# A change to a kernel

A Trainium2 kernel in Tile. Each change is traced through the code before it is run; then its result is given, and at the end why.

## The inputs

From the reference program:

~~~python
D_MODEL = 2048
BATCH = 1
SEQ = 512
DEPTH = 1
HEAD_DIM = 64
N_HEADS_SWA = 16
N_KV_SWA = 4
N_HEADS_SB = 16
WINDOW = 128
BLOCK = 128
MEM_LEN = 256
N_HEADS_MEM = 4
HEAD_DIM_MEM = D_MODEL // N_HEADS_MEM
D_SWA = N_HEADS_SWA * HEAD_DIM
D_KV_SWA = N_KV_SWA * HEAD_DIM
D_SB = N_HEADS_SB * HEAD_DIM
D_MIX = D_SWA + D_SB
D_IN = D_SWA + 2 * D_KV_SWA + 3 * D_SB
D_FF = -(-8 * D_MODEL // (3 * 256)) * 256
ALPHA = (2.0 * DEPTH) ** 0.25
BETA = (8.0 * DEPTH) ** -0.25
LN_EPS = 1e-5
RMS_EPS = 1e-6
kernel_name = "hymba_swa_sink_stickbreak_deepnorm_layer"
_first_inputs = setup_inputs
_narrow_inputs = setup_inputs
~~~

The reference program's inputs, by name, type and shape:

~~~text
x: float32 [1, 512, 2048]
mem: float32 [1, 256, 2048]
w_in: float32 [1, 2048, 4608]
sinks: float32 [1, 16]
g_swa: float32 [1, 1024]
g_sb: float32 [1, 1024]
w_o: float32 [1, 2048, 2048]
ln1_g: float32 [1, 2048]
ln1_b: float32 [1, 2048]
w_q_mem: float32 [1, 2048, 2048]
w_kv_mem: float32 [1, 2048, 4096]
w_o_mem: float32 [1, 2048, 2048]
ln2_g: float32 [1, 2048]
ln2_b: float32 [1, 2048]
w_gate_up: float32 [1, 2048, 11264]
w_down: float32 [1, 5632, 2048]
ln3_g: float32 [1, 2048]
ln3_b: float32 [1, 2048]
~~~

## The kernel

This version passes the check below. Parts that the changes do not touch are left out, as marked.

~~~python
from contextlib import ExitStack
import numpy as np
import concourse.bass as bass
import concourse.tile as tile
from concourse import mybir
from concourse._compat import with_exitstack
F32 = mybir.dt.float32
F32R = mybir.dt.float32r
AF = mybir.ActivationFunctionType
ALU = mybir.AluOpType
AX = mybir.AxisListType
P = 128
S = 512
D = 2048
NCH = D // P
NT = S // P
M = 256
FF = 5632
NFT = FF // P
ALPHA = 2.0 ** 0.25
LN_EPS = 1e-5
RMS_EPS = 1e-6
MEM_SCALE = 512.0 ** -0.5
FF_CHUNKS = [6, 6, 5, 3, 2]
LAG = 2
SIDE = 2
SIDE2 = 2
SIDE3 = 2
AHEAD = 2
HALVED = 2
def a_head(j, half):
    return 4 * (2 * (j // 4) + half) + j % 4
@with_exitstack
def layer(ctx, tc, io, out):
# ... lines 35 to 37 left out
    PS = bass.MemoryType.PSUM
    const = ctx.enter_context(tc.tile_pool(name="const", bufs=1))
    px = ctx.enter_context(tc.tile_pool(name="px", bufs=4))
    pm = ctx.enter_context(tc.tile_pool(name="pm", bufs=14))
    pt = ctx.enter_context(tc.tile_pool(name="pt", bufs=2))
    pg = ctx.enter_context(tc.tile_pool(name="pg", bufs=4))
    pw = ctx.enter_context(tc.tile_pool(name="pw", bufs=3))
    sm = ctx.enter_context(tc.tile_pool(name="sm", bufs=2))
    ps = ctx.enter_context(tc.tile_pool(name="ps", bufs=1, space=PS))
    dram = ctx.enter_context(tc.tile_pool(name="dram", bufs=1, space=bass.MemoryType.DRAM))
    def xtile(half, shape, name, dt=F32R):
        return px.tile(shape, dt, tag=f"x{half}", name=name)
    def mtile(shape, name, dt=F32R):
        return pm.tile(shape, dt, tag="m", name=name)
    def ttile(role, shape, name, dt=F32):
        return pt.tile(shape, dt, tag=f"t{role}", name=name)
    def gtile(shape, name, dt=F32):
        return pg.tile(shape, dt, tag="g", name=name)
    def otile(name):
        return sm.tile([P, 512], F32, tag="o", name=name, bufs=4)
    def f32(ap):
        return ap.bitcast(F32)
    def ps_z(name):
        return ps.tile([P, 2, 512], F32, tag="z", name=name, bufs=2)
    def ps_lin(name):
        return ps.tile([P, 512], F32, tag="lin", name=name, bufs=2)
    def ps_tr(name):
        return ps.tile([P, 512], F32, tag="tr", name=name)
    def ps_av(name):
        return ps.tile([P, 512], F32, tag="av", name=name)
    def four_banks(i, name):
        if i % 2 == 0:
            a, b = ps_z(f"{name}a"), ps_z(f"{name}b")
            return [a[:, 0], b[:, 0], a[:, 1], b[:, 1]]
        return [ps_lin(f"{name}a"), ps_lin(f"{name}b"), ps_tr(f"{name}c"), ps_av(f"{name}d")]
    def split(hi, lo, src):
        nc.scalar.copy(hi, src)
        return nc.vector.tensor_tensor(lo, src, f32(hi), op=ALU.subtract)
    def urgent(f, *args, **kw):
        with tc.high_priority():
            f(*args, **kw)
    def stage(src, name, parts=1):
        st = pw.tile([P, 1024], F32, tag="ws", name=f"{name}s")
        for i in range(parts):
            sl = cs(i, 1024 // parts)
            nc.sync.dma_start(st[:, sl], src[:, sl])
        return st
    def unit(src, name, parts=1):
        st = stage(src, name, parts)
        hi = pw.tile([P, 1024], F32R, tag="wh", name=f"{name}h")
        lo = pw.tile([P, 1024], F32R, tag="wl", name=f"{name}l")
        for i in range(parts):
            sl = cs(i, 1024 // parts)
            latest[0] = split(hi[:, sl], lo[:, sl], st[:, sl]).ins
        return hi, lo
    latest = [None]
    def mm3(acc, lhs, rhs, first, last):
        lh, ll = lhs
        rh, rl = rhs
        nc.tensor.matmul(acc, lh, rh, start=first, stop=False)
        nc.tensor.matmul(acc, lh, rl, start=False, stop=False)
        nc.tensor.matmul(acc, ll, rh, start=False, stop=last)
    def at(pair, *idx):
        return pair[0][idx], pair[1][idx]
    ALL = slice(None)
    def cs(i, w):
        return slice(i * w, (i + 1) * w)
    nc.scalar.preload_act_table_set("natural_log_exp_and_others")
    ident = const.tile([P, P], F32, name="ident")
    dmt = const.tile([P, 2, 256], F32, name="dmt")
    bd = const.tile([P, P], F32R, name="bd")
    nsink = const.tile([P, 16], F32, name="nsink")
    gq = const.tile([P, 16], F32, name="gq")
    ones = const.tile([P, 1], F32, name="ones")
    nc.gpsimd.memset(ones, 1.0)
    def load_consts():
        bdf = otile("bdf")[:, :P]
        snk = otile("snk")[:, :16]
        nc.sync.dma_start(ident, io["ident"])
        nc.sync.dma_start(dmt, io["dmt"])
        nc.sync.dma_start(bdf, io["bd"])
        nc.vector.tensor_copy(bd, bdf)
        nc.sync.dma_start(snk, io["sinks"].partition_broadcast(P))
        nc.vector.tensor_scalar_mul(nsink, snk, -1.0)
        nc.sync.dma_start(gq, io["g_mix"])
    xh = [xtile(i // 2, [P, 4, 512], f"xh{i}") for i in range(4)]
    xl = [xtile(i // 2, [P, 4, 512], f"xl{i}") for i in range(4)]
    def xc(c):
        return xh[c // 4][:, c % 4], xl[c // 4][:, c % 4]
    vb = [(mtile([P, 1024], f"vbh{t}"), mtile([P, 1024], f"vbl{t}")) for t in range(NT)]
    va = (mtile([P, NT, 256], "vah"), mtile([P, NT, 256], "val"))
    for nb in range(2):
        acc = four_banks(nb, f"v{nb}")
# ... lines 131 to 145 left out
    acc = four_banks(0, "va")
# ... lines 147 to 157 left out
        acc = ps_lin(f"pj{name}")
# ... lines 159 to 164 left out
        hl = gtile([P, 2, 512], name, F32R)
# ... lines 166 to 173 left out
    def load_mem():
        mh = [xtile(0, [P, 8, M], f"mh{i}") for i in range(2)]
        ml = [xtile(0, [P, 8, M], f"ml{i}") for i in range(2)]
        for u in range(4):
            st = stage(io["memT"][u], f"mem{u}").rearrange("p (c n) -> p c n", c=4)
            sl = slice((u % 2) * 4, (u % 2) * 4 + 4)
            split(mh[u // 2][:, sl], ml[u // 2][:, sl], st)
        mem["c"] = lambda c: (mh[c // 8][:, c % 8], ml[c // 8][:, c % 8])
    def mem_project(src, name, dst):
        mc = mem["c"]
        for o in range(16):
            acc = ps_lin(f"{name}p{o}")
            for u in range(2):
                w = unit(src[o, u], f"w{name}{o}_{u}")
                for c in range(8):
                    mm3(acc[:, :M], at(w, ALL, cs(c, P)), mc(8 * u + c), u == 0 and c == 0, u == 1 and c == 7)
                    if c % 2 == 1 and (c < 7 or u < 1):
                        yield
            urgent(split, *dst(o), acc[:, :M])
            yield
    def mem_values():
        load_mem()
        th = [xtile(1, [P, 8, M], f"mvh{i}") for i in range(2)]
        tl = [xtile(1, [P, 8, M], f"mvl{i}") for i in range(2)]
        mem["v"] = lambda c: (th[c // 8][:, c % 8], tl[c // 8][:, c % 8])
        yield from mem_project(io["w_mv"], "mv", mem["v"])
    mix_d = dram.tile([8, P, 1024], F32, name="mix_d")
    class Head:
        def __init__(self, i):
            self.i = i
            self.o = None
        def take(self, av, st):
            if self.o is None:
                self.o = otile(f"o{self.i}")
            oo = self.o[:, cs(st, 256)].rearrange("p (b n) -> p b n", b=2)
            a3 = av.rearrange("p (b n) -> p b n", b=2)
            nc.scalar.copy(oo[0:64], a3[0:64, :, 0:128])
            nc.vector.tensor_copy(oo[64:128], a3[64:128, :, 128:256])
            if st == 1:
                o, i = self.o, self.i
                self.v, self.r = otile(f"v{i}"), otile(f"r{i}")
                self.sq = mtile([P, 2, 512], f"sq{i}")
                nc.scalar.activation(self.sq[:, 0], o, AF.Square)
                nc.vector.tensor_tensor(self.v, o, o, op=ALU.mult)
                nc.vector.tensor_tensor(self.sq[:, 1], self.v, f32(self.sq[:, 0]), op=ALU.subtract)
        def norm(self):
            o, i, v, r, sq = self.o, self.i, self.v, self.r, self.sq
            ms = ps_tr(f"ms{i}")
            nc.tensor.matmul(ms, bd, sq[:, 0], start=True, stop=False)
            nc.tensor.matmul(ms, bd, sq[:, 1], start=False, stop=True)
            nc.vector.tensor_scalar_add(v, ms, RMS_EPS)
            nc.scalar.activation(r, v, AF.Ln)
            nc.scalar.activation(r, r, AF.Exp, scale=-0.5)
            nc.vector.tensor_tensor(v, v, r, op=ALU.mult)
            nc.vector.tensor_tensor(v, v, r, op=ALU.mult)
            nc.vector.tensor_scalar(v, v, -0.5, 1.5, op0=ALU.mult, op1=ALU.add)
            nc.vector.tensor_tensor(r, r, v, op=ALU.mult)
            nc.vector.scalar_tensor_tensor(o, o, gq[:, i:i + 1], r, op0=ALU.mult, op1=ALU.mult)
            nc.gpsimd.dma_start(mix_d[i // 2][:, cs(i % 2, 512)], o)
    class Stick:
        def __init__(self, p, n, head, avs):
            self.p, self.n, self.head, self.avs = p, n, head, avs
            self.needs = [("kb", p), ("qb", p)]
        def scores(self):
            p, n = self.p, self.n
            q, k = proj["qb", p], proj["kb", p]
            nk = (n + 1) * P
            z = ps_z(f"zb{p}_{n}")
            for h in range(2):
                r = cs(h, 64)
                mm3(z[:, h, :nk], at(q, r, cs(n, P)), at(k, r, slice(0, nk)), True, True)
            zz = z[:, :, :nk]
            dg = cs(n, P)
            nlt = ttile(0, [P, 2, 512], f"nl{p}_{n}")
            nl = nlt[:, :, :nk]
            a = mtile([P, 2, 512], f"a{p}_{n}", F32)
            nc.scalar.activation(nl, zz, AF.Abs)
            nc.scalar.activation(nl, nl, AF.Exp, scale=-1.0)
            nc.scalar.activation(nl, nl, AF.Ln, bias=1.0)
            nc.vector.scalar_tensor_tensor(nl, zz, 0.0, nl, op0=ALU.max, op1=ALU.add)
            nc.gpsimd.affine_select(out=nlt[:, :, dg], in_=nlt[:, :, dg], compare_op=ALU.is_gt, fill=0.0,
                                    base=0, channel_multiplier=1, pattern=[[0, 2], [-1, P]])
            for h in range(2):
                nc.vector.tensor_tensor_scan(a[:, h, :nk][:, ::-1], ones.to_broadcast([P, nk]),
                                             nlt[:, h, :nk][:, ::-1], 0.0, op0=ALU.mult, op1=ALU.add)
            nc.vector.tensor_tensor(a[:, :, :nk], zz, a[:, :, :nk], op=ALU.subtract)
            nc.scalar.activation(a[:, :, :nk], a[:, :, :nk], AF.Exp)
            nc.gpsimd.affine_select(out=a[:, :, dg], in_=a[:, :, dg], compare_op=ALU.is_gt, fill=0.0,
                                    base=0, channel_multiplier=1, pattern=[[0, 2], [-1, P]])
            self.a = a
        def parts(self):
            p, n = self.p, self.n
            def turn(kk):
                if kk == 0:
                    self.pth = ttile(2, [P, 1024], f"pbh{p}_{n}", F32R)
                    self.ptl = ttile(3, [P, 1024], f"pbl{p}_{n}", F32R)
                nn = min(2, n + 1 - kk)
                tr = ps_tr(f"trb{p}_{n}_{kk}")
                for i in range(nn):
                    for h in range(2):
                        nc.tensor.transpose(tr[:, cs(2 * i + h, P)], self.a[:, h, cs(kk + i, P)], ident)
                sl = slice(kk * 256, (kk + nn) * 256)
                urgent(split, self.pth[:, sl], self.ptl[:, sl], tr[:, :nn * 256])
            def values(kk):
                if kk == 0 and n % 2 == 0:
                    self.avs[n // 2] = ps_av(f"avb{p}_{n}")
                av = self.avs[n // 2]
                for kt in range(kk, min(kk + 2, n + 1)):
                    sl = slice(kt * 256, kt * 256 + 256)
                    mm3(av[:, cs(n % 2, 256)], at(vb[kt], ALL, cs(p, P)), (self.pth[:, sl], self.ptl[:, sl]),
                        kt == 0, kt == n)
                if n % 2 == 1 and kk + 2 >= n:
                    urgent(self.head.take, av, n // 2)
            kks = range(0, n + 1, 2)
            return [lambda kk=kk: turn(kk) for kk in kks] + [lambda kk=kk: values(kk) for kk in kks]
    class Window:
        def __init__(self, j, st, head):
            self.j, self.st, self.head = j, st, head
            self.needs = [("ka", j // 4), ("qa", j)]
        def scores(self):
            j, st = self.j, self.st
            q, k = proj["qa", j], proj["ka", j // 4]
            z = ps_z(f"za{j}_{st}")
            for h in range(2):
                r = cs(h, 64)
                for b in range(2):
                    n = 2 * st + b
                    k0 = max(n - 1, 0) * P
                    mm3(z[:, h, cs(b, 256)], at(q, r, cs(n, P)), at(k, r, slice(k0, k0 + 256)), True, True)
            s = mtile([P, 2, 512], f"sa{j}_{st}", F32)
            s4 = s.rearrange("p h (b n) -> p (h b) n", b=2)
            for h in range(2):
                dist = dmt if st == 0 else dmt[:, 1:2].to_broadcast([P, 2, 256])
                slope = 2.0 ** (-8.0 * (a_head(j, h) + 1) / 16)
                nc.vector.scalar_tensor_tensor(
                    s[:, h].rearrange("p (b n) -> p b n", b=2), dist, -float(np.float32(slope)),
                    z[:, h].rearrange("p (b n) -> p b n", b=2), op0=ALU.mult, op1=ALU.add)
            mx = sm.tile([P, 4], F32, tag="mx", name=f"mx{j}_{st}")
            nm = sm.tile([P, 4], F32, tag="nm", name=f"nm{j}_{st}")
            rs = sm.tile([P, 4], F32, tag="rs", name=f"rs{j}_{st}")
            mx2 = mx.rearrange("p (h b) -> p h b", b=2)
            nm2 = nm.rearrange("p (h b) -> p h b", b=2)
            nc.vector.tensor_reduce(mx, s4, axis=AX.X, op=ALU.max)
            nsk = nsink[:, 2 * j:2 * j + 2].unsqueeze(2).to_broadcast([P, 2, 2])
            nc.vector.scalar_tensor_tensor(nm2, mx2, -1.0, nsk, op0=ALU.mult, op1=ALU.min)
            for i in range(4):
                nc.scalar.activation(s4[:, i], s4[:, i], AF.Exp, bias=nm[:, i:i + 1], accum_out=rs[:, i:i + 1])
            nc.vector.tensor_tensor(mx2, nm2, nsk, op=ALU.subtract)
            nc.scalar.activation(mx, mx, AF.Exp)
            nc.vector.tensor_tensor(rs, rs, mx, op=ALU.add)
            nc.vector.reciprocal(rs, rs)
            nc.vector.tensor_tensor(s4, s4, rs.unsqueeze(2).to_broadcast([P, 4, 256]), op=ALU.mult)
            self.s = s
        def parts(self):
            j, st = self.j, self.st
            def kts(b):
                n = 2 * st + b
                return [0] if n == 0 else [n - 1, n]
            def turn(b):
                s = self.s
                if b == 0:
                    self.pth = ttile(2, [P, 1024], f"pah{j}_{st}", F32R)
                    self.ptl = ttile(3, [P, 1024], f"pal{j}_{st}", F32R)
                tr = ps_tr(f"tra{j}_{st}_{b}")
                for i in range(len(kts(b))):
                    for h in range(2):
                        nc.tensor.transpose(tr[:, cs(2 * i + h, P)], s[:, h, b * 256 + i * P:b * 256 + (i + 1) * P], ident)
                w = len(kts(b)) * 256
                urgent(split, self.pth[:, b * 512:b * 512 + w], self.ptl[:, b * 512:b * 512 + w], tr[:, :w])
            def values(b):
                if b == 0:
                    self.av = ps_av(f"ava{j}_{st}")
                ks = kts(b)
                for i, kt in enumerate(ks):
                    sl = slice(b * 512 + i * 256, b * 512 + i * 256 + 256)
                    mm3(self.av[:, cs(b, 256)], at(va, ALL, kt, cs(j // 4, P)), (self.pth[:, sl], self.ptl[:, sl]),
                        i == 0, i == len(ks) - 1)
                if b == 1:
                    urgent(self.head.take, self.av, st)
            return [lambda: turn(0), lambda: turn(1), lambda: values(0), lambda: values(1)]
    class Filler:
        def __init__(self):
            self.todo = []
            self.done = 0
        def add(self, gen):
            self.todo.append(gen)
        def run(self, n):
            while n > 0 and self.todo:
                try:
                    next(self.todo[0])
                    n -= 1
                    self.done += 1
                except StopIteration:
                    self.todo.pop(0)
        def until(self, key):
            while key not in proj:
                self.run(1)
        def drain(self):
            while self.todo:
                self.run(1)
# ... lines 374 to 390 left out
    for i in range(len(steps) + LAG + 2):
# ... lines 392 to 394 left out
        prev = i - LAG - 1
        if prev >= 0 and prev % 6 in (3, 5):
            pieces.insert(min(4, len(pieces)), steps[prev].head.norm)
        plan.append(pieces)
    for k in range(0, len(plan), 6):
        lo = max(k - 1, 0)
        window = plan[lo:k + 5]
        count = sum(len(pieces) for pieces in window)
        quanta = 64 if k in (0, 24) else 48
        base, n = fill.done, 0
        for i, pieces in enumerate(window, lo):
            for key in (steps[i].needs if i < len(steps) else []) + (steps[i + 1].needs if i + 1 < len(steps) else []):
                fill.until(key)
            for piece in pieces:
                piece()
                n += 1
                fill.run(base + quanta * n // count - fill.done)
    fill.drain()
    kts = [mtile([P, 4, M], f"kt{i}") if i % 4 == 1 else ttile({0: 0, 2: 2, 3: 3}[i % 4], [P, 4, M], f"kt{i}", F32R)
           for i in range(8)]
    def kt(c):
        return kts[c // 4][:, c % 4], kts[4 + c // 4][:, c % 4]
    mixh = [mtile([P, 2, 512], f"mixh{i}") for i in range(8)]
    mixl = [gtile([P, 2, 512], f"mixl{i}", F32R) if i < 4 else xtile(0, [P, 2, 512], f"mixl{i}") for i in range(8)]
    def load_mix(u):
        st = stage(mix_d[u], f"mix{u}").rearrange("p (c n) -> p c n", c=2)
        split(mixh[u], mixl[u], st)
    for i, _ in enumerate(mem_project(io["w_mk"], "mk", kt)):
        if i % 16 == 15 and i // 16 < 8 and i // 16 % 2:
            load_mix(i // 32)
    kp_d = dram.tile([2, 8, P, 1024], F32, name="kp_d")
    for hp in range(2):
        for i2 in range(8):
            kq = mtile([P, 2, 512], f"kq{hp}_{i2}", F32)
            acc = [ps_lin(f"kq{hp}_{i2}_0"), ps_lin(f"kq{hp}_{i2}_1")] if i2 % 2 else [
                ps_tr(f"kq{hp}_{i2}_0"), ps_av(f"kq{hp}_{i2}_1")]
            for hh in range(2):
                h = 2 * hp + hh
                w = unit(io["w_mq"][h, i2], f"wmq{h}_{i2}")
                for i in range(2):
                    for c in range(4):
                        o = c * 256 + i * P
                        mm3(acc[i][:, cs(hh, M)], at(w, ALL, slice(o, o + P)), kt(4 * h + c), c == 0, c == 3)
            for i in range(2):
                urgent(nc.scalar.copy, kq[:, i], acc[i])
            nc.gpsimd.dma_start(kp_d[hp, i2], kq)
            if hp == 1 and i2 % 2 == 0:
                load_mix(4 + i2 // 2)
    vt = mem["v"]
    vo_d = dram.tile([4, 4, P, 1024], F32, name="vo_d")
    chunks, at0 = [], 0
    for n in FF_CHUNKS:
        chunks.append(list(range(at0, at0 + n)))
        at0 += n
    def coming():
        for nb in range(4):
            for u in range(8):
                yield io["w_o"][nb, u], f"wo{nb}_{u}"
        for h in range(4):
            for nb in range(4):
                for u in range(2):
                    yield io["w_mo"][nb, h, u], f"wmo{nb}_{h}_{u}"
        for hp in range(2):
            for u in range(8):
                yield kp_d[hp, u], f"kp{hp}_{u}"
        for half in range(2):
            for pair in range(2):
                for h in range(4):
                    for nb in (2 * pair, 2 * pair + 1):
                        yield vo_d[nb, h], f"wvo{half}_{nb}_{h}"
        def glu_units(prs, name):
            for pr in prs:
                for f in (2 * pr, 2 * pr + 1):
                    for gu in range(2):
                        for u in range(2):
                            yield io["w_gu"][f, gu, u], f"wgu{name}{f}_{gu}_{u}"
        def down_units(prs):
            for nb in range(4):
                for pr in prs:
                    yield io["w_dn"][pr, nb], f"wdn{pr}_{nb}"
        for half in range(2):
            yield from glu_units(chunks[0][:HALVED], f"{half}_")
        skip = HALVED
        for ch in chunks[:-2]:
            yield from glu_units(ch[skip:], "")
            yield from down_units(ch)
            skip = 0
        yield from glu_units(chunks[-2] + chunks[-1], "")
        yield from down_units(chunks[-2])
    source = coming()
    ahead = []
    def next_unit():
        while len(ahead) <= AHEAD:
            n = next(source, None)
            if n is None:
                break
            ahead.append(unit(*n))
        return ahead.pop(0)
    y = []
    for t in range(NT):
        y.append([ttile(t, [P, 1024], f"y{t}_{i}") if t != 1 else mtile([P, 1024], f"y{t}_{i}", F32) for i in range(2)])
    def ycol(t, nb):
        return y[t][nb // 2][:, cs(nb % 2, 512)]
    def residual(t, nb, acc):
        urgent(nc.vector.scalar_tensor_tensor, ycol(t, nb), ycol(t, nb), ALPHA, acc, op0=ALU.mult, op1=ALU.add)
    stats = {}
    def bn(name, t, nb):
        if (name, t) not in stats:
            stats[name, t] = sm.tile([P, 4, 6], F32, tag="bst", name=f"{name}st{t}", bufs=4)
        nc.vector.bn_stats(stats[name, t][:, nb], ycol(t, nb))
    for nb in range(4):
        acc = four_banks(nb, f"wo{nb}")
        for u in range(8):
            w = next_unit()
            for c in range(2):
                for t in range(NT):
                    k = 2 * u + c
                    lhs = (mixh[u][:, c, cs(t, P)], mixl[u][:, c, cs(t, P)])
                    mm3(acc[t], lhs, at(w, ALL, cs(c, 512)), k == 0, k == 15)
            if nb == 0:
                nc.sync.dma_start(y[u % 4][u // 4], io["x_nat"][u % 4, u // 4])
        for t in range(NT):
            residual(t, nb, acc[t])
            bn("n1", t, nb)
    def load_gb(gname, bname):
        g = [gtile([P, 1024], f"{gname}{i}") for i in range(2)]
        b = [gtile([P, 1024], f"{bname}{i}") for i in range(2)]
        for i in range(2):
            nc.sync.dma_start(g[i], io[gname][cs(i, 1024)].partition_broadcast(P))
            nc.sync.dma_start(b[i], io[bname][cs(i, 1024)].partition_broadcast(P))
        return g, b
    def layer_norm(t, name, gb):
        mv = sm.tile([P, 4], F32, tag="mv", name=f"{name}mv{t}", bufs=4)
        nc.vector.bn_aggr(mv[:, 0:2], stats[name, t])
        mu, v, r0, r1 = (mv[:, i:i + 1] for i in range(4))
        nc.vector.tensor_scalar_add(v, v, LN_EPS)
        nc.scalar.activation(r0, v, AF.Ln)
        nc.scalar.activation(r0, r0, AF.Exp, scale=-0.5)
        nc.vector.scalar_tensor_tensor(r1, r0, v, r0, op0=ALU.mult, op1=ALU.mult)
        nc.vector.tensor_scalar(r1, r1, -0.5, 1.5, op0=ALU.mult, op1=ALU.add)
        nc.vector.tensor_tensor(r0, r0, r1, op=ALU.mult)
        return normalise(t, mu, r0, gb)
    def normalise(t, mu, r0, gb):
        g, b = gb
        for nb in range(4):
            yc = ycol(t, nb)
            gc, bc = g[nb // 2][:, cs(nb % 2, 512)], b[nb // 2][:, cs(nb % 2, 512)]
            nc.vector.scalar_tensor_tensor(yc, yc, mu, gc, op0=ALU.subtract, op1=ALU.mult)
            yield
            nc.vector.scalar_tensor_tensor(yc, yc, r0, bc, op0=ALU.mult, op1=ALU.add)
            yield
    def transposed(name):
        hh = [xtile(i // 2, [P, 4, 512], f"{name}h{i}") for i in range(4)]
        hl = [xtile(i // 2, [P, 4, 512], f"{name}l{i}") for i in range(4)]
        def put(t, nb, bank):
            tr = bank(f"{name}tr{t}_{nb}")
            for c in range(4):
                o = (nb % 2) * 512 + c * P
                nc.tensor.transpose(tr[:, cs(c, P)], y[t][nb // 2][:, o:o + P], ident)
            urgent(split, hh[nb][:, :, cs(t, P)], hl[nb][:, :, cs(t, P)], tr.rearrange("p (c n) -> p c n", c=4))
            yield
        return put, lambda c: (hh[c // 4][:, c % 4], hl[c // 4][:, c % 4])
    def ps_z1(name):
        return ps_z(name)[:, 0]
    spare = [ps_tr, ps_av, ps_lin, ps_lin]
    def free_bank(name):
        spare.append(spare.pop(0))
        return spare[-1](name)
    class Side(Filler):
        def run(self, n):
            if self.todo:
                with tc.issue_after(latest[0]):
                    super().run(n)
    side = Side()
    gb = load_gb("ln1_g", "ln1_b")
    put, hc = transposed("h1")
    for t in range(NT):
        side.add(layer_norm(t, "n1", gb))
        if t > 0:
            side.add(put(t - 1, 0, free_bank))
            side.add(put(t - 1, 1, free_bank))
    for t, nb in [(3, 0), (3, 1)] + [(t, 2) for t in range(NT)]:
        side.add(put(t, nb, free_bank))
    for h in range(4):
        for nb in range(4):
            acc = ps_z(f"vo{nb}_{h}")
            for u in range(2):
                w = next_unit()
                for c in range(2):
                    for i in range(2):
                        mm3(acc[:, i], at(vt(4 * h + 2 * u + c), ALL, cs(i, P)), at(w, ALL, cs(c, 512)),
                            u == 0 and c == 0, u == 1 and c == 1)
                side.run(SIDE)
            vs = mtile([P, 2, 512], f"vos{nb}_{h}", F32)
            urgent(nc.scalar.copy, vs, acc)
            nc.gpsimd.dma_start(vo_d[nb, h], vs)
    side.drain()
    gb2 = load_gb("ln2_g", "ln2_b")
    for t in range(NT):
        side.add(put(t, 3, free_bank))
    pth = [mtile([P, 2, 512], f"pmh{h}") for h in range(4)]
    ptl = [mtile([P, 2, 512], f"pml{h}") for h in range(4)]
    def soft(hp, t, sc):
        sc = sc.rearrange("p (h m) -> p h m", h=2)
        pr = mtile([P, 2, M], f"pr{hp}_{t}", F32)
        nm = sm.tile([P, 2], F32, tag="nm", name=f"mnm{hp}_{t}")
        rs = sm.tile([P, 2], F32, tag="rs", name=f"mrs{hp}_{t}")
        nc.vector.tensor_reduce(nm, sc, axis=AX.X, op=ALU.max)
        nc.vector.tensor_scalar_mul(nm, nm, -MEM_SCALE)
        for i in range(2):
            nc.scalar.activation(pr[:, i], sc[:, i], AF.Exp, bias=nm[:, i:i + 1], scale=MEM_SCALE,
                                 accum_out=rs[:, i:i + 1])
        nc.vector.reciprocal(rs, rs)
        nc.vector.tensor_tensor(pr, pr, rs.unsqueeze(2).to_broadcast([P, 2, M]), op=ALU.mult)
        def turn(tr):
            for i in range(2):
                for m in range(2):
                    nc.tensor.transpose(tr[:, cs(2 * i + m, P)], pr[:, i, cs(m, P)], ident)
            for i in range(2):
                h = 2 * hp + i
                urgent(split, pth[h][:, :, cs(t, P)], ptl[h][:, :, cs(t, P)],
                       tr[:, cs(i, 256)].rearrange("p (m n) -> p m n", m=2))
        return turn
    turns = []
    for hp in range(2):
        acc = four_banks(hp, f"s{hp}")
        tail = []
        for u in range(8):
            w = next_unit()
            if hp == 1 and u >= 6:
                tail.append((u, w))
                continue
            for c in range(2):
                k = 2 * u + c
                for t in range(NT):
                    mm3(acc[t], at(hc(k), ALL, cs(t, P)), at(w, ALL, cs(c, 512)), k == 0, k == 15)
                if hp == 0 and k >= 2:
                    side.run(1)
                if hp == 1 and k in (4, 6, 8, 10):
                    turns.pop(0)(ps_z1(f"ptr0_{k}"))
        for t in range(NT):
            for u, w in tail:
                for c in range(2):
                    k = 2 * u + c
                    mm3(acc[t], at(hc(k), ALL, cs(t, P)), at(w, ALL, cs(c, 512)), False, k == 15)
            turns.append(soft(hp, t, acc[t]))
    def pmem(h, c, t):
        return pth[h][:, c, cs(t, P)], ptl[h][:, c, cs(t, P)]
    side.drain()
    put, hc = transposed("h2")
    for half in range(2):
        for pair in range(2):
            acc = four_banks(pair, f"pvo{half}_{pair}")
            spare[:] = [ps_tr, ps_av, ps_lin, ps_lin] if pair == 0 else [ps_z1]
            for h in range(4):
                for j in range(2):
                    nb = 2 * pair + j
                    w = next_unit()
                    if turns and half == 0 and pair == 0 and h >= 2:
                        turns.pop(0)(ps_lin(f"ptr1_{h}_{j}"))
                        if h == 2 and j == 0:
                            turns.pop(0)(ps_lin("ptr1_1"))
                    for c in range(2):
                        for i in range(2):
                            mm3(acc[2 * i + j], pmem(h, c, 2 * half + i), at(w, ALL, cs(c, 512)),
                                h == 0 and c == 0, h == 3 and c == 1)
                    side.run(SIDE2)
            for i in range(2):
                for j in range(2):
                    t, nb = 2 * half + i, 2 * pair + j
                    residual(t, nb, acc[2 * i + j])
                    bn("n2", t, nb)
        for i in range(2):
            side.add(layer_norm(2 * half + i, "n2", gb2))
        if half == 0:
            for i in range(2):
                for nb in range(4):
                    side.add(put(i, nb, free_bank))
    spare[:] = [ps_tr, ps_av, ps_z1, ps_z1]
    for i in range(2):
        for nb in range(4):
            side.add(put(2 + i, nb, free_bank))
    def glu(fh, fl, ga, ua, name):
        sg = otile(name)[:, :ga.shape[-1]]
        nc.scalar.activation(sg, ga, AF.Silu)
        nc.vector.tensor_tensor(sg, sg, ua, op=ALU.mult)
        split(fh, fl, sg)
    def gate_up(a, cols):
        for u in range(2):
            w = next_unit()
            for c in range(8):
                mm3(a, at(w, ALL, cs(c, P)), at(hc(8 * u + c), ALL, cols), u == 0 and c == 0, u == 1 and c == 7)
            side.run(SIDE3)
    def ftiles(pr):
        return mtile([P, 2, 512], f"fh{pr}"), mtile([P, 2, 512], f"fl{pr}")
    def swiglu(pr):
        fh, fl = ftiles(pr)
        for i in range(2):
            acc = []
            for gu in range(2):
                acc.append(ps_lin(f"gu{2 * pr + i}_{gu}"))
                gate_up(acc[gu], ALL)
            glu(fh[:, i], fl[:, i], acc[0], acc[1], f"sg{pr}_{i}")
        return fh, fl
    def swiglu_halves(prs):
        fs = [ftiles(pr) for pr in prs]
        for half in range(2):
# ... lines 702 to 714 left out
        for nb in blocks:
# ... lines 716 to 730 left out
    gb = load_gb("ln3_g", "ln3_b")
# ... lines 732 to 739 left out
    def resident():
        for pr in chunks[-1]:
            for half in range(2):
                wh, wl = xtile(half, [P, 2, 1024], f"rh{pr}_{half}"), xtile(half, [P, 2, 1024], f"rl{pr}_{half}")
                for i in range(2):
                    nb = 2 * half + i
                    split(wh[:, i], wl[:, i], stage(io["w_dn"][pr, nb], f"wdn{pr}_{nb}"))
                    res[pr, nb] = (wh[:, i], wl[:, i])
                    yield
    down(chunks[-2], f1, [0])
    side.add(resident())
    down(chunks[-2], f1, [1, 2, 3])
    side.drain()
    for t in range(NT):
        acc = four_banks(t, f"dl{t}")
        n = len(chunks[-1])
        for nb in range(4):
            for i, pr in enumerate(chunks[-1]):
                for c in range(2):
                    mm3(acc[nb], at(f2[i], ALL, c, cs(t, P)), at(res[pr, nb], ALL, cs(c, 512)),
                        i == 0 and c == 0, i == n - 1 and c == 1)
            urgent(nc.vector.tensor_tensor, ycol(t, nb), ycol(t, nb), acc[nb], op=ALU.add)
            bn("n3", t, nb)
        for _ in layer_norm(t, "n3", gb):
            pass
        for nb in range(4):
            nc.sync.dma_start(out[cs(t, P), cs(nb, 512)], ycol(t, nb))
def _tiles_ws(w):
    k, n = w.shape
    return np.ascontiguousarray(w.reshape(k // 1024, 8, P, n // P, P).transpose(3, 0, 2, 1, 4)).reshape(
        n // P, k // 1024, P, 1024)
def _tiles_as(w):
    k, n = w.shape
    return np.ascontiguousarray(w.reshape(k // 256, 2, P, n // 512, 512).transpose(3, 0, 2, 1, 4)).reshape(
        n // 512, k // 256, P, 1024)
def _arrange(inp):
    a = {k: np.asarray(v) for k, v in inp.items()}
    x, mem = a["x"][0], a["mem"][0]
    w_in = a["w_in"][0]
    order = [a_head(j, half) for j in range(8) for half in range(2)]
    rows = np.concatenate([np.arange(h * 64, h * 64 + 64) for h in order])
    r = {}
# ... lines 782 to 818 left out
def kernel(**inputs):
    import concourse.bacc as bacc
    from concourse.bass_utils import run_bass_kernel_spmd
    arrays = _arrange(inputs)
    nc = bacc.Bacc("TRN2", target_bir_lowering=False, num_devices=1)
    io = {k: nc.dram_tensor(f"in_{k}", v.shape, mybir.dt.from_np(v.dtype), kind="ExternalInput").ap()
          for k, v in arrays.items()}
    out = nc.dram_tensor("out_0", (S, D), F32, kind="ExternalOutput").ap()
    with tile.TileContext(nc) as tc:
        layer(tc, io, out)
    r = run_bass_kernel_spmd(nc, [{f"in_{k}": v for k, v in arrays.items()}], core_ids=[0])
    return r.results[0]["out_0"].reshape(1, S, D)
~~~

## The check

Each version is built for the chip and then run in the instruction-level simulator with its race detector on. The run must end, and the outputs must be finite and agree with the reference within bounds. A version can fail by a data race, a semaphore race, a deadlock, NaN or inf, wrong values, a read of memory that it has not written, or a refusal by the build. The simulator fills memory that was never written with NaN and refuses most reads of bytes that still belong to an earlier tile. Tile gives a tile its slot at its first write; tiles of one tag take their slots in the order in which the code first writes them, while other ready work may be reordered; a deadlock over slots is found when the kernel is built.

## Change 1, to the kernel above

~~~diff
--- before.py
+++ after.py
@@ -97,6 +97,11 @@
         nc.tensor.matmul(acc, lh, rh, start=first, stop=False)
         nc.tensor.matmul(acc, lh, rl, start=False, stop=False)
         nc.tensor.matmul(acc, ll, rh, start=False, stop=last)
+    def both(operands):
+        heads = [operands(h, cs(h, 64)) for h in range(2)]
+        for i, j in ((0, 0), (0, 1), (1, 0)):
+            for acc, lhs, rhs in heads:
+                nc.tensor.matmul(acc, lhs[i], rhs[j], start=(i, j) == (0, 0), stop=i == 1)
     def at(pair, *idx):
         return pair[0][idx], pair[1][idx]
     ALL = slice(None)
@@ -221,7 +226,7 @@
             ms = ps_tr(f"ms{i}")
             nc.tensor.matmul(ms, bd, sq[:, 0], start=True, stop=False)
             nc.tensor.matmul(ms, bd, sq[:, 1], start=False, stop=True)
-            nc.vector.tensor_scalar_add(v, ms, RMS_EPS)
+            urgent(nc.vector.tensor_scalar_add, v, ms, RMS_EPS)
             nc.scalar.activation(r, v, AF.Ln)
             nc.scalar.activation(r, r, AF.Exp, scale=-0.5)
             nc.vector.tensor_tensor(v, v, r, op=ALU.mult)
@@ -239,9 +244,7 @@
             q, k = proj["qb", p], proj["kb", p]
             nk = (n + 1) * P
             z = ps_z(f"zb{p}_{n}")
-            for h in range(2):
-                r = cs(h, 64)
-                mm3(z[:, h, :nk], at(q, r, cs(n, P)), at(k, r, slice(0, nk)), True, True)
+            both(lambda h, r: (z[:, h, :nk], at(q, r, cs(n, P)), at(k, r, slice(0, nk))))
             zz = z[:, :, :nk]
             dg = cs(n, P)
             nlt = ttile(0, [P, 2, 512], f"nl{p}_{n}")
@@ -294,12 +297,10 @@
             j, st = self.j, self.st
             q, k = proj["qa", j], proj["ka", j // 4]
             z = ps_z(f"za{j}_{st}")
-            for h in range(2):
-                r = cs(h, 64)
-                for b in range(2):
-                    n = 2 * st + b
-                    k0 = max(n - 1, 0) * P
-                    mm3(z[:, h, cs(b, 256)], at(q, r, cs(n, P)), at(k, r, slice(k0, k0 + 256)), True, True)
+            for b in range(2):
+                n = 2 * st + b
+                keys = slice(max(n - 1, 0) * P, max(n - 1, 0) * P + 256)
+                both(lambda h, r: (z[:, h, cs(b, 256)], at(q, r, cs(n, P)), at(k, r, keys)))
             s = mtile([P, 2, 512], f"sa{j}_{st}", F32)
             s4 = s.rearrange("p h (b n) -> p (h b) n", b=2)
             for h in range(2):
@@ -410,36 +411,19 @@
                 n += 1
                 fill.run(base + quanta * n // count - fill.done)
     fill.drain()
-    kts = [mtile([P, 4, M], f"kt{i}") if i % 4 == 1 else ttile({0: 0, 2: 2, 3: 3}[i % 4], [P, 4, M], f"kt{i}", F32R)
-           for i in range(8)]
+    kth = [mtile([P, 4, M], f"kth{i}") for i in range(4)]
+    ktl = [gtile([P, 4, M], f"ktl{i}", F32R) for i in range(4)]
     def kt(c):
-        return kts[c // 4][:, c % 4], kts[4 + c // 4][:, c % 4]
+        return kth[c // 4][:, c % 4], ktl[c // 4][:, c % 4]
     mixh = [mtile([P, 2, 512], f"mixh{i}") for i in range(8)]
-    mixl = [gtile([P, 2, 512], f"mixl{i}", F32R) if i < 4 else xtile(0, [P, 2, 512], f"mixl{i}") for i in range(8)]
+    mixl = [mtile([P, 2, 512], f"mixl{i}") if i < 2 else ttile((0, 2, 3)[i % 3], [P, 2, 512], f"mixl{i}", F32R)
+            for i in range(8)]
     def load_mix(u):
         st = stage(mix_d[u], f"mix{u}").rearrange("p (c n) -> p c n", c=2)
         split(mixh[u], mixl[u], st)
     for i, _ in enumerate(mem_project(io["w_mk"], "mk", kt)):
-        if i % 16 == 15 and i // 16 < 8 and i // 16 % 2:
-            load_mix(i // 32)
-    kp_d = dram.tile([2, 8, P, 1024], F32, name="kp_d")
-    for hp in range(2):
-        for i2 in range(8):
-            kq = mtile([P, 2, 512], f"kq{hp}_{i2}", F32)
-            acc = [ps_lin(f"kq{hp}_{i2}_0"), ps_lin(f"kq{hp}_{i2}_1")] if i2 % 2 else [
-                ps_tr(f"kq{hp}_{i2}_0"), ps_av(f"kq{hp}_{i2}_1")]
-            for hh in range(2):
-                h = 2 * hp + hh
-                w = unit(io["w_mq"][h, i2], f"wmq{h}_{i2}")
-                for i in range(2):
-                    for c in range(4):
-                        o = c * 256 + i * P
-                        mm3(acc[i][:, cs(hh, M)], at(w, ALL, slice(o, o + P)), kt(4 * h + c), c == 0, c == 3)
-            for i in range(2):
-                urgent(nc.scalar.copy, kq[:, i], acc[i])
-            nc.gpsimd.dma_start(kp_d[hp, i2], kq)
-            if hp == 1 and i2 % 2 == 0:
-                load_mix(4 + i2 // 2)
+        if i % 16 == 15:
+            load_mix(i // 16)
     vt = mem["v"]
     vo_d = dram.tile([4, 4, P, 1024], F32, name="vo_d")
     chunks, at0 = [], 0
@@ -455,8 +439,9 @@
                 for u in range(2):
                     yield io["w_mo"][nb, h, u], f"wmo{nb}_{h}_{u}"
         for hp in range(2):
-            for u in range(8):
-                yield kp_d[hp, u], f"kp{hp}_{u}"
+            for i2 in range(8):
+                for h in (2 * hp, 2 * hp + 1):
+                    yield io["w_mq"][h, i2], f"wmq{h}_{i2}"
         for half in range(2):
             for pair in range(2):
                 for h in range(4):
@@ -490,9 +475,8 @@
                 break
             ahead.append(unit(*n))
         return ahead.pop(0)
-    y = []
-    for t in range(NT):
-        y.append([ttile(t, [P, 1024], f"y{t}_{i}") if t != 1 else mtile([P, 1024], f"y{t}_{i}", F32) for i in range(2)])
+    x0 = [xtile(0, [P, 2, 1024], f"x0_{t}", F32) for t in range(NT)]
+    y = [[x0[t][:, i] for i in range(2)] for t in range(NT)]
     def ycol(t, nb):
         return y[t][nb // 2][:, cs(nb % 2, 512)]
     def residual(t, nb, acc):
@@ -516,14 +500,23 @@
         for t in range(NT):
             residual(t, nb, acc[t])
             bn("n1", t, nb)
-    def load_gb(gname, bname):
-        g = [gtile([P, 1024], f"{gname}{i}") for i in range(2)]
-        b = [gtile([P, 1024], f"{bname}{i}") for i in range(2)]
+    def load_gb(gname, bname, tile_of=gtile):
+        g = [tile_of([P, 1024], f"{gname}{i}", F32) for i in range(2)]
+        b = [tile_of([P, 1024], f"{bname}{i}", F32) for i in range(2)]
         for i in range(2):
             nc.sync.dma_start(g[i], io[gname][cs(i, 1024)].partition_broadcast(P))
             nc.sync.dma_start(b[i], io[bname][cs(i, 1024)].partition_broadcast(P))
         return g, b
-    def layer_norm(t, name, gb):
+    def measure(name, ts, nbs):
+        for t in ts:
+            for nb in nbs:
+                bn(name, t, nb)
+            yield
+    def layer_norm(t, name, gb, shared=(), to=None):
+        yield from normalise(t, *moments(t, name), gb, shared, to or y[t])
+        if to:
+            y[t] = to
+    def moments(t, name):
         mv = sm.tile([P, 4], F32, tag="mv", name=f"{name}mv{t}", bufs=4)
         nc.vector.bn_aggr(mv[:, 0:2], stats[name, t])
         mu, v, r0, r1 = (mv[:, i:i + 1] for i in range(4))
@@ -533,20 +526,23 @@
         nc.vector.scalar_tensor_tensor(r1, r0, v, r0, op0=ALU.mult, op1=ALU.mult)
         nc.vector.tensor_scalar(r1, r1, -0.5, 1.5, op0=ALU.mult, op1=ALU.add)
         nc.vector.tensor_tensor(r0, r0, r1, op=ALU.mult)
-        return normalise(t, mu, r0, gb)
-    def normalise(t, mu, r0, gb):
+        return mu, r0
+    def normalise(t, mu, r0, gb, shared, to):
         g, b = gb
         for nb in range(4):
-            yc = ycol(t, nb)
+            yc, yn = ycol(t, nb), to[nb // 2][:, cs(nb % 2, 512)]
+            engine = nc.gpsimd if nb in shared else nc.vector
             gc, bc = g[nb // 2][:, cs(nb % 2, 512)], b[nb // 2][:, cs(nb % 2, 512)]
-            nc.vector.scalar_tensor_tensor(yc, yc, mu, gc, op0=ALU.subtract, op1=ALU.mult)
+            engine.scalar_tensor_tensor(yn, yc, mu, gc, op0=ALU.subtract, op1=ALU.mult)
             yield
-            nc.vector.scalar_tensor_tensor(yc, yc, r0, bc, op0=ALU.mult, op1=ALU.add)
+            engine.scalar_tensor_tensor(yn, yn, r0, bc, op0=ALU.mult, op1=ALU.add)
             yield
     def transposed(name):
-        hh = [xtile(i // 2, [P, 4, 512], f"{name}h{i}") for i in range(4)]
-        hl = [xtile(i // 2, [P, 4, 512], f"{name}l{i}") for i in range(4)]
+        hh, hl = {}, {}
         def put(t, nb, bank):
+            if nb not in hh:
+                hh[nb] = xtile(nb // 2, [P, 4, 512], f"{name}h{nb}")
+                hl[nb] = xtile(nb // 2, [P, 4, 512], f"{name}l{nb}")
             tr = bank(f"{name}tr{t}_{nb}")
             for c in range(4):
                 o = (nb % 2) * 512 + c * P
@@ -566,15 +562,14 @@
                 with tc.issue_after(latest[0]):
                     super().run(n)
     side = Side()
-    gb = load_gb("ln1_g", "ln1_b")
+    gb = load_gb("ln1_g", "ln1_b", mtile)
     put, hc = transposed("h1")
     for t in range(NT):
-        side.add(layer_norm(t, "n1", gb))
-        if t > 0:
-            side.add(put(t - 1, 0, free_bank))
-            side.add(put(t - 1, 1, free_bank))
-    for t, nb in [(3, 0), (3, 1)] + [(t, 2) for t in range(NT)]:
-        side.add(put(t, nb, free_bank))
+        to = [mtile([P, 1024], f"y{t}_{i}", F32) if t == 1 else ttile(t, [P, 1024], f"y{t}_{i}") for i in range(2)]
+        side.add(layer_norm(t, "n1", gb, to=to))
+    for nb in range(2):
+        for t in range(NT):
+            side.add(put(t, nb, free_bank))
     for h in range(4):
         for nb in range(4):
             acc = ps_z(f"vo{nb}_{h}")
@@ -589,14 +584,30 @@
             urgent(nc.scalar.copy, vs, acc)
             nc.gpsimd.dma_start(vo_d[nb, h], vs)
     side.drain()
-    gb2 = load_gb("ln2_g", "ln2_b")
-    for t in range(NT):
-        side.add(put(t, 3, free_bank))
-    pth = [mtile([P, 2, 512], f"pmh{h}") for h in range(4)]
-    ptl = [mtile([P, 2, 512], f"pml{h}") for h in range(4)]
+    for nb in range(2, 4):
+        for t in range(NT):
+            side.add(put(t, nb, free_bank))
+    pth, ptl = {}, {}
+    def keys(hp, i2):
+        name = f"kq{hp}_{i2}"
+        banks = (ps_lin, ps_lin), (ps_tr, ps_av)
+        acc = [bank(f"{name}_{i}") for i, bank in enumerate(banks[i2 % 2])]
+        spare[:] = banks[1 - i2 % 2]
+        kh, kl = mtile([P, 2, 512], f"{name}h"), mtile([P, 2, 512], f"{name}l")
+        for hh in range(2):
+            w = next_unit()
+            for i in range(2):
+                for c in range(4):
+                    o = c * 256 + i * P
+                    mm3(acc[i][:, cs(hh, M)], at(w, ALL, slice(o, o + P)), kt(4 * (2 * hp + hh) + c), c == 0, c == 3)
+            if hp == 0 and hh == 0:
+                side.run(1)
+        for i in range(2):
+            urgent(split, kh[:, i], kl[:, i], acc[i])
+        return kh, kl
     def soft(hp, t, sc):
         sc = sc.rearrange("p (h m) -> p h m", h=2)
-        pr = mtile([P, 2, M], f"pr{hp}_{t}", F32)
+        pr = otile(f"pr{hp}_{t}").rearrange("p (h m) -> p h m", h=2)
         nm = sm.tile([P, 2], F32, tag="nm", name=f"mnm{hp}_{t}")
         rs = sm.tile([P, 2], F32, tag="rs", name=f"mrs{hp}_{t}")
         nc.vector.tensor_reduce(nm, sc, axis=AX.X, op=ALU.max)
@@ -612,48 +623,50 @@
                     nc.tensor.transpose(tr[:, cs(2 * i + m, P)], pr[:, i, cs(m, P)], ident)
             for i in range(2):
                 h = 2 * hp + i
+                if h not in pth:
+                    pth[h], ptl[h] = mtile([P, 2, 512], f"pmh{h}"), mtile([P, 2, 512], f"pml{h}")
                 urgent(split, pth[h][:, :, cs(t, P)], ptl[h][:, :, cs(t, P)],
                        tr[:, cs(i, 256)].rearrange("p (m n) -> p m n", m=2))
         return turn
     turns = []
+    def scores(acc, i2, kq, ts):
+        for t in ts:
+            for c in range(2):
+                k = 2 * i2 + c
+                mm3(acc[t], at(hc(k), ALL, cs(t, P)), at(kq, ALL, c), k == 0, k == 15)
+    kq = keys(0, 0)
     for hp in range(2):
-        acc = four_banks(hp, f"s{hp}")
-        tail = []
-        for u in range(8):
-            w = next_unit()
-            if hp == 1 and u >= 6:
-                tail.append((u, w))
-                continue
-            for c in range(2):
-                k = 2 * u + c
-                for t in range(NT):
-                    mm3(acc[t], at(hc(k), ALL, cs(t, P)), at(w, ALL, cs(c, 512)), k == 0, k == 15)
-                if hp == 0 and k >= 2:
-                    side.run(1)
-                if hp == 1 and k in (4, 6, 8, 10):
-                    turns.pop(0)(ps_z1(f"ptr0_{k}"))
-        for t in range(NT):
-            for u, w in tail:
-                for c in range(2):
-                    k = 2 * u + c
-                    mm3(acc[t], at(hc(k), ALL, cs(t, P)), at(w, ALL, cs(c, 512)), False, k == 15)
-            turns.append(soft(hp, t, acc[t]))
+        acc = four_banks(0, f"s{hp}")
+        for i2 in range(8):
+            following = keys(*divmod(8 * hp + i2 + 1, 8)) if (hp, i2) != (1, 7) else None
+            if i2 < 7:
+                scores(acc, i2, kq, range(NT))
+            kq = following if i2 < 7 else kq
+            if hp == 1 and i2 in (2, 3, 4, 5):
+                turns.pop(0)(ps_lin(f"ptr0_{i2}"))
+        last, kq = kq, following
+        done = {}
+        for ts in ((0, 2), (1, 3)):
+            scores(acc, 7, last, ts[:1])
+            scores(acc, 7, last, ts[1:])
+            done.update((t, soft(hp, t, acc[t])) for t in ts)
+        turns += [done[t] for t in range(NT)]
     def pmem(h, c, t):
         return pth[h][:, c, cs(t, P)], ptl[h][:, c, cs(t, P)]
-    side.drain()
+    gb2 = load_gb("ln2_g", "ln2_b")
     put, hc = transposed("h2")
     for half in range(2):
         for pair in range(2):
-            acc = four_banks(pair, f"pvo{half}_{pair}")
-            spare[:] = [ps_tr, ps_av, ps_lin, ps_lin] if pair == 0 else [ps_z1]
+            acc = four_banks(1 - pair, f"pvo{half}_{pair}")
+            spare[:] = [ps_tr, ps_av, ps_lin, ps_lin] if pair == 1 else [ps_z1]
             for h in range(4):
                 for j in range(2):
                     nb = 2 * pair + j
                     w = next_unit()
                     if turns and half == 0 and pair == 0 and h >= 2:
-                        turns.pop(0)(ps_lin(f"ptr1_{h}_{j}"))
+                        turns.pop(0)(ps_z1(f"ptr1_{h}_{j}"))
                         if h == 2 and j == 0:
-                            turns.pop(0)(ps_lin("ptr1_1"))
+                            turns.pop(0)(ps_z1("ptr1_1"))
                     for c in range(2):
                         for i in range(2):
                             mm3(acc[2 * i + j], pmem(h, c, 2 * half + i), at(w, ALL, cs(c, 512)),
@@ -663,7 +676,7 @@
                 for j in range(2):
                     t, nb = 2 * half + i, 2 * pair + j
                     residual(t, nb, acc[2 * i + j])
-                    bn("n2", t, nb)
+            side.add(measure("n2", (2 * half, 2 * half + 1), (2 * pair, 2 * pair + 1)))
         for i in range(2):
             side.add(layer_norm(2 * half + i, "n2", gb2))
         if half == 0:
@@ -759,8 +772,8 @@
                     mm3(acc[nb], at(f2[i], ALL, c, cs(t, P)), at(res[pr, nb], ALL, cs(c, 512)),
                         i == 0 and c == 0, i == n - 1 and c == 1)
             urgent(nc.vector.tensor_tensor, ycol(t, nb), ycol(t, nb), acc[nb], op=ALU.add)
-            bn("n3", t, nb)
-        for _ in layer_norm(t, "n3", gb):
+            urgent(bn, "n3", t, nb)
+        for _ in layer_norm(t, "n3", gb, {2: (2, 3), 3: (3,)}.get(t, ())):
             pass
         for nb in range(4):
             nc.sync.dma_start(out[cs(t, P), cs(nb, 512)], ycol(t, nb))
~~~

### Trace

1. Hunks in order.
 - `both` emits the three products for h=0 and h=1 alternately; used in both `scores` methods on `z` (tag z, two banks).
 - The `ms` read in `norm` becomes urgent.
 - `kts` becomes `kth` (m) and `ktl` (g); `mixl` goes to m and t0/t2/t3; `load_mix` runs every 16 quanta; the `kp_d` block goes.
 - `coming` yields `w_mq`; `y` starts as `x0` tiles (tag x0).
 - `load_gb` takes an allocator; `measure`, `moments` and a lazy `layer_norm` with `to` and `shared` are added.
 - `transposed` allocates on first use; ln1 gains go to m; `keys` and `scores` replace the staged `kp` units; `pr` moves to tag o; `pth`/`ptl` become lazy.
 - The pvo banks swap; `bn` for n2 becomes side work; n3 puts some normalising on `nc.gpsimd`.

2. `both`. Order is (0,0) h0, h1; (0,1) h0, h1; (1,0) h0, h1. `start` is true on the first, and `stop=i == 1` on the third. Do two row tiles (partitions 0-63 and 64-127) meet in one bank? Outputs are `z[:, 0]` and `z[:, 1]`, each 512 fp32, so 2048 bytes, one bank each. The Trainium skill's PSUM page forbids different row tiles in one bank at once; these differ. In `Window`, b=1 restarts a bank only after b=0's group there has ended, so clearing its bits costs nothing.

3. Slots at the mk stage. m has 14: `kth` 4 + `mixh` 8 + `mixl` 2 = 14, and no other m tile is first written before the `wo` loop ends. t tags: i=2..7 give roles 3,0,2,3,0,2, two per tag with bufs=2. g: `ktl` takes all 4; the next g tiles are `gb2`, after the last `keys`. Quanta per o are 4+3+1 = 8, so 128 in all; `i % 16 == 15` gives eight calls, u=0..7. The `mix_d` writers (`norm`) are all emitted before.

4. `x0`. Four [P, 2, 1024] F32 tiles are 8 KiB, equal to the tag's [P, 4, 512]. Their predecessors mh/ml are last read in mk, before the `wo` loop. The DMA at u writes `y[u % 4][u // 4]`, covering all eight halves in nb=0; the first `residual` follows. Each t slot for the new y needs `mixl`, last read in the same loop, before any LN1 write.

5. LN1 with `to`. Does `put` see the old y? `y[t] = to` runs when the generator ends; `Filler.run` meets `StopIteration` before advancing to the next entry, and the puts are queued behind all four norms. `normalise` fetches `ycol(t, nb)` while y is still `x0`. Steps: 32 + 8 puts = 40, against 32 runs of 2 = 64. h1 for nb 0 and 1 takes the x0 slots after every norm has read them. m then holds `kth` 4, ln1 4, y1 2, leaving 4 for `vs`. Every needed release is earlier in the code.

6. h1 nb 2 and 3. Is each block put before `scores` reads it? `keys(0, i2)` performs one put each. Before `scores(acc, 4, ...)`, keys 0..5 have run: six puts, nb=2 complete. Before i2=6, keys 0..7: eight puts, nb=3 complete. The x1 slots come from th/tl, last read in the vo loop. The KeyError question on the lazy dictionaries closes the same way.

7. `keys` banks. i2=0 uses lin, lin with spare tr, av; i2=1 uses tr, av with spare lin. Accumulators are z a/b throughout. hp=1 takes new z tiles only once `soft(0, t)` has read the old ones, which precede. `spare[:]` is set before `side.run`. Units per `keys` call: two, in order h=2hp, 2hp+1, matching `coming`.

8. Pipeline of kq. At (0,0) `following` = keys(0,1), scores use keys(0,0). At (0,7) kq stays keys(0,7) and `following` = keys(1,0); `last, kq = kq, following` sets both right. At (1,7) `following` is None and unused. Slots at hp=1: `kth` 2 and 3, 2 + y1 2 + `pmh/pml` 0,1 4 + two kq pairs 4 = 12 of 14. A new pair needs at most the pair two back, whose scores were emitted earlier, so there is no cycle.

9. `soft`. `pr` takes tag o, 4 bufs: four of hp=0, freed by the turns at (1,2..5) before hp=1 writes four more. t order 0,2,1,3 is restored by `turns += [done[t] ...]`. For pvo, two turns (t=0,1) run before h=2 reads t=0,1; their z1 tiles are free because pair 0 now accumulates in lin, lin, tr, av.

10. Side steps in pvo. After half 0: measure 2 + norms 16 + puts 8 = 26. Half 1 pair 0 runs 16; pair 1 has 10 left plus 2 from measure, and room for 16. So h2 of t=0,1 is complete before the gate-up. The final batch is 2+16+8 = 26; half 0 of the halved units, through printed `gate_up`, gives 2·2·2·2 runs of 2 = 32, assuming the omitted `swiglu_halves` follows its name. `measure` for all four nb precedes each `moments`; bst has 4 bufs, n1 already read.

11. `issue_after(latest[0])` orders side Vector work behind the split of unit cur+2. With three slots that split waits for cur-1's matmuls, already emitted: closed.

12. `nc.gpsimd.scalar_tensor_tensor` in n3: operands are y, g, b and [P,1] pointers, all in SBUF, so the GpSimd-PSUM ban is not touched. Both instructions on a column use the same partitions, so each core reads its own writes; Tile orders them against Vector and the DMA. Whether this form exists for GpSimd the Trainium skill does not say; it does list elementwise work as legal though slow.

13. Space: no tag is added and no tag's largest tile grows, so the total is that of the earlier version. `kp_d` has no remaining printed reader.

14. Nothing found fails. The riskiest new access is `scores` reading `hh[nb]` filled only by side work, closed by `if hp == 0 and hh == 0: side.run(1)` with exactly eight puts in time. The residual doubt is the GpSimd instruction and the exact fit of 14 m slots. The forecast is a pass.

Verdict before the run: it passes the check (chance of passing: 83 in 100).

### Result

The version was refused by the build.

~~~text
ValueError: I-20400: Engine Pool is invalid for TensorScalarPtr instruction. Must be DVE. A scalar_tensor_tensor runs only on the Vector engine (DVE), and the compiler refuses the program. Use nc.vector.scalar_tensor_tensor
  line 841, in kernel: layer(tc, io, out)
  line 776, in layer: for _ in layer_norm(t, "n3", gb, {2: (2, 3), 3: (3,)}.get(t, ())):
  line 516, in layer_norm: yield from normalise(t, *moments(t, name), gb, shared, to or y[t])
  line 536, in normalise: engine.scalar_tensor_tensor(yn, yc, mu, gc, op0=ALU.subtract, op1=ALU.mult)
~~~

## Trying a fix

The message refuses a `scalar_tensor_tensor` on Pool: the instruction, TensorScalarPtr, must run on DVE. The change set `engine = nc.gpsimd if nb in shared else nc.vector` and sent both fused calls through `engine`. `shared` is empty for t=0 and t=1 of n3; at t=2 it is (2, 3), so nb=2 reaches the subtract-and-multiply call, the message's line 536. The multiply-and-add call below has the same slip, as has nb=3 at t=3. Step 12 left the form open. A repair must keep the shared columns on GpSimd with an instruction that engine has. The Trainium skill's GPSIMD Engine Reference lists `tensor_tensor` there. Four such calls, with `mu` and `r0` broadcast along the row, compute the same. Mending `normalise` covers every caller; clearing `shared` would abandon the aim.

~~~diff
--- before.py
+++ after.py
@@ -532,9 +532,16 @@
         for nb in range(4):
             yc, yn = ycol(t, nb), to[nb // 2][:, cs(nb % 2, 512)]
-            engine = nc.gpsimd if nb in shared else nc.vector
             gc, bc = g[nb // 2][:, cs(nb % 2, 512)], b[nb // 2][:, cs(nb % 2, 512)]
-            engine.scalar_tensor_tensor(yn, yc, mu, gc, op0=ALU.subtract, op1=ALU.mult)
+            if nb in shared:
+                nc.gpsimd.tensor_tensor(yn, yc, mu.to_broadcast([P, 512]), op=ALU.subtract)
+                nc.gpsimd.tensor_tensor(yn, yn, gc, op=ALU.mult)
+                yield
+                nc.gpsimd.tensor_tensor(yn, yn, r0.to_broadcast([P, 512]), op=ALU.mult)
+                nc.gpsimd.tensor_tensor(yn, yn, bc, op=ALU.add)
+                yield
+                continue
+            nc.vector.scalar_tensor_tensor(yn, yc, mu, gc, op0=ALU.subtract, op1=ALU.mult)
             yield
-            engine.scalar_tensor_tensor(yn, yn, r0, bc, op0=ALU.mult, op1=ALU.add)
+            nc.vector.scalar_tensor_tensor(yn, yn, r0, bc, op0=ALU.mult, op1=ALU.add)
             yield
     def transposed(name):
~~~

Every GpSimd operation in `normalise` is now a `tensor_tensor` over SBUF, with the fused form's order of arithmetic and no new tile. Each instruction covers the same 128 partitions, so each core reads its own writes. The broadcast operand copies a form already used with `ones`. The larger risk is a hidden fault: the refusal came before slots were scheduled, so the exact fit of 14 m slots and the side work remain untested; a recount finds no cycle. Chance of passing: 80 in 100.

The patched version passed the check.

The run confirms that the build accepts the four `tensor_tensor` forms on GpSimd and that the outputs agree with the reference; the patched version was not run on a chip. The patch cures the fault for the check and keeps the shared columns on GpSimd. It gives up the fused form there, two instructions per column block becoming four. The fit of the m slots held in the same run, but no hunk was tested alone.

## Why change 1 failed

The deciding rule comes from the message: a `scalar_tensor_tensor` runs only on the Vector engine, wherever its operands lie. In the kernel before the change the same two calls in `normalise` were written `nc.vector.scalar_tensor_tensor`, which is what protected them.

On a chip. The build refuses this version, so no program exists and nothing reaches a chip.

The trace in hindsight. Step 12 reached the deciding line and let it go. It left open whether this form exists for GpSimd, leaned on elementwise work being "legal though slow", and step 14 carried this as residual doubt under a forecast of a pass. The legality of a fused two-operation form with a pointer scalar does not follow from elementwise work in general. In the printed kernel every `scalar_tensor_tensor` was on `nc.vector`, and the printed uses of `nc.gpsimd` were only `memset`, `affine_select` and `dma_start`; this was a warning, though not proof.

Step 5 counts correctly: "32 + 8 puts = 40, against 32 runs of 2 = 64". The vo loop has 4·4·2 = 32 calls with `SIDE` 2, so 64 is right and the conclusion stands. The norm count 4·8 = 32 holds as well.

To carry over. When a change moves an instruction to another engine, especially through a variable such as `engine`, check that this exact instruction form is accepted there. Operands in a legal memory, and a page that allows other elementwise operations on that engine, do not establish it.
